# A change to a kernel

A Trainium2 kernel in raw Bass. Each change is traced through the code before it is run; then its result is given, and at the end why.

## The inputs

From the reference program:

~~~python
D_MODEL = 1024
BATCH = 1
SEQ = 1024
DEPTH = 1
CHUNK = 64
Q_BLOCK = 2 * CHUNK
N_META = 16
HEAD_DIM = 64
MIX_WIDTH = D_MODEL
ATTN_WIDTH = MIX_WIDTH // 2
CONV_WIDTH = MIX_WIDTH - ATTN_WIDTH
N_ATTN_HEADS = ATTN_WIDTH // HEAD_DIM
N_MIX_GROUPS = MIX_WIDTH // HEAD_DIM
CONV_K = 3
SPLIT_SIZES = (ATTN_WIDTH, ATTN_WIDTH, ATTN_WIDTH, N_ATTN_HEADS, CONV_WIDTH, CONV_WIDTH, CONV_WIDTH)
IN_WIDTH = sum(SPLIT_SIZES)
N_GROUPS = 4
EXPERTS_PER_GROUP = 8
N_EXPERTS = N_GROUPS * EXPERTS_PER_GROUP
TOP_K = 2
D_EXPERT = D_MODEL // 2
MOE_BLOCK = 128
EPS = 1e-6
kernel_name = "hymba_fox_shortconv_hmoe_block"
_drawn_inputs = setup_inputs
def setup_inputs(seed: int = 0) -> dict:
    key = jax.random.key(seed)
    ks = jax.random.split(key, 20)
    f32 = jnp.float32
    nrm = lambda k, shape, scale: jax.random.normal(k, shape, f32) * scale
    return {
        'x': nrm(ks[0], (BATCH, SEQ, D_MODEL), 1.0),
        'meta_tokens': nrm(ks[1], (N_META, D_MODEL), 1.0),
        'attn_norm': 1.0 + nrm(ks[2], (DEPTH, D_MODEL), 0.02),
        'w_in': nrm(ks[3], (DEPTH, D_MODEL, IN_WIDTH), D_MODEL ** -0.5),
        'b_forget': jax.random.uniform(ks[4], (DEPTH, N_ATTN_HEADS), f32, 1.0, 4.0),
        'conv_w': nrm(ks[5], (DEPTH, CONV_K, CONV_WIDTH), CONV_K ** -0.5),
        'mix_norm': 1.0 + nrm(ks[6], (DEPTH, MIX_WIDTH), 0.02),
        'w_out': nrm(ks[7], (DEPTH, MIX_WIDTH, D_MODEL), MIX_WIDTH ** -0.5),
        'ffn_norm': 1.0 + nrm(ks[8], (DEPTH, D_MODEL), 0.02),
        'w_router_group': nrm(ks[9], (DEPTH, D_MODEL, N_GROUPS), D_MODEL ** -0.5),
        'b_router_group': nrm(ks[10], (DEPTH, N_GROUPS), 0.01),
        'w_router_expert': nrm(ks[11], (DEPTH, D_MODEL, N_EXPERTS), D_MODEL ** -0.5),
        'b_router_expert': nrm(ks[12], (DEPTH, N_EXPERTS), 0.01),
        'w_gate': nrm(ks[13], (DEPTH, N_EXPERTS, D_MODEL, D_EXPERT), D_MODEL ** -0.5),
        'w_up': nrm(ks[14], (DEPTH, N_EXPERTS, D_MODEL, D_EXPERT), D_MODEL ** -0.5),
        'w_down': nrm(ks[15], (DEPTH, N_EXPERTS, D_EXPERT, D_MODEL), D_EXPERT ** -0.5),
        'final_norm': 1.0 + nrm(ks[16], (D_MODEL,), 0.02),
    }
def setup_inputs(seed=0):
    import zlib
    import numpy as np
    out = dict(_drawn_inputs(seed))
    spreads = {}
    factors = {'ffn_norm': 3.03, 'b_router_group': 6.559, 'b_router_expert': 6.368, 'final_norm': 2.858}
    for name, (base, spread) in spreads.items():
        noise = np.random.default_rng([zlib.crc32(name.encode()), seed]).standard_normal(out[name].shape)
        drawn = base * np.exp(spread * noise) if base else spread * noise
        out[name] = __import__('jax').numpy.asarray(drawn.astype(out[name].dtype))
    for name, factor in factors.items():
        out[name] = (out[name] * factor).astype(out[name].dtype)
    return out
~~~

## The kernel

This version passes the check below. Parts that the changes do not touch are left out, as marked.

~~~python
import concourse.bass as bass
from concourse import mybir
from contextlib import ExitStack, contextmanager
F32 = mybir.dt.float32
F32R = mybir.dt.float32r
BF16 = mybir.dt.bfloat16
I32 = mybir.dt.int32
ACT = mybir.ActivationFunctionType
ALU = mybir.AluOpType
AX = mybir.AxisListType
P = 128
SEQ, META, D = 1024, 16, 1024
L = SEQ + META
NT = SEQ // P
KD = D // P
# ... lines 16 to 19 left out
NG, EPG, NE, DE = 4, 8, 32, 512
# ... lines 21 to 23 left out
BLK = 96
OVB = 2 * SEQ // BLK // 2 * 2 + 2
NBLK = NE + OVB
UNITS, UNIT = 6, 2048
NB_LESS = SEQ // BLK
BANK = 512
# ... lines 30 to 47 left out
class Core:
    def __init__(self, nc, ctx):
        self.nc, self.ctx = nc, ctx
# ... lines 51 to 55 left out
    def semaphores(self):
        used = []
# ... lines 58 to 67 left out
    def sb(self, ctx, name, shape, dt):
        return ctx.enter_context(self.nc.sbuf_tensor(name, shape, dt))
    def ps(self, ctx, name, shape, dt=F32):
        return ctx.enter_context(self.nc.psum_tensor(name, shape, dt))
# ... lines 72 to 101 left out
def norm_and_transpose(c, nc, x, meta_tokens, attn_norm):
    with ExitStack() as ctx:
# ... lines 104 to 116 left out
        with nc.Block() as block:
# ... lines 118 to 130 left out
            def _(act):
# ... lines 132 to 145 left out
                def high(slot, n, m, col):
                    wait_apart(act, turned, n, passed)
                    nc.scalar.activation(c.zh[:, :, bass.ds(col, m)],
                                         pz[slot][:].rearrange("p (k t) -> p k t", t=P)[:, :, 0:m],
                                         ACT.Copy).then_inc(hi_done, 1)
# ... lines 151 to 165 left out
            def _(dve):
# ... lines 167 to 171 left out
                def low(slot, n, m, col):
                    dve.wait_ge(hi_done, n)
                    nc.vector.tensor_tensor(c.zl[:, :, bass.ds(col, m)],
                                            pz[slot][:].rearrange("p (k t) -> p k t", t=P)[:, :, 0:m],
                                            c.zh[:, :, bass.ds(col, m)].bitcast(F32), ALU.subtract).then_inc(lo_done, 1)
# ... lines 177 to 180 left out
                dve.sem_inc(scaled, 1)
                dve.sem_inc(lo_done, 1)
# ... lines 183 to 196 left out
            def _(pe):
# ... lines 198 to 203 left out
                pe.sem_inc(turned, 1)
# ... lines 205 to 209 left out
def three_passes(nc, out, xh, xl, wh, wl, first, last):
    nc.tensor.matmul(out, xh, wh, start=first, stop=False)
    nc.tensor.matmul(out, xh, wl, start=False, stop=False)
    return nc.tensor.matmul(out, xl, wh, start=False, stop=last)
PASSES = 3 * KD
def project(nc, c, outs, wh, wl, cols, m=P, a=0, b=PASSES):
    for n_pass in range(a, b):
        k = n_pass // 3
        w, z = ((wh, c.zh), (wh, c.zl), (wl, c.zh))[n_pass % 3]
        for out, (at, n) in zip(outs, cols):
            mm = nc.tensor.matmul(out, w[:, k, 0:m], z[:, k, at:at + n], start=n_pass == 0, stop=n_pass == PASSES - 1)
# ... lines 221 to 230 left out
def mixers(c, nc, w_in, b_forget, conv_w):
    GR = [tile_groups(i) for i in range(NT)] * 2
    STEPS = 2 * NT
    before = [sum(len(g) for g in GR[:s]) for s in range(STEPS + 1)]
# ... lines 235 to 244 left out
    with ExitStack() as ctx:
        raw = [c.sb(ctx, f"a_raw{s}", [P, KD, P], F32) for s in range(2)]
        wh = [c.sb(ctx, f"a_wh{t}", [P, KD, P], F32R) for t in range(2)]
        wl = [c.sb(ctx, f"a_wl{t}", [P, KD, P], F32R) for t in range(2)]
# ... lines 249 to 279 left out
        S = {n: c.sem("a_" + n) for n in names}
# ... lines 281 to 289 left out
        OUTS = [halves, banks(s3), banks(pj), banks(pj), banks(pj), halves, halves]
        COLS = [q_cols, CHUNKS, CHUNKS, CHUNKS, CHUNKS, q_cols, q_cols]
# ... lines 292 to 296 left out
        with nc.Block() as block:
# ... lines 298 to 328 left out
            def _(act):
                nc.scalar.preload_act_table_set(LN_AND_EXP)
                def split_high(i, t):
                    act.wait_ge(raw_in[t % 2], i * (16 * WT // 2) + 16 * (t // 2 + 1))
                    act.wait_ge(S["projected"], i * WT + (t + 1))
                    nc.scalar.activation(wh[t % 2][:], raw[t % 2][:], ACT.Copy).then_inc(S["split_hi"], 1)
                act.wait_ge(F["w_in"], 32)
                nc.scalar.activation(f_wh[:], f_w[:], ACT.Copy).then_inc(F["w_hi"], 1)
# ... lines 337 to 344 left out
                with act.Fori(0, PAIRS) as i:
# ... lines 346 to 356 left out
                    nc.scalar.activation(qs[upper, 1, :], pj[upper, 0:SEQ], ACT.Copy, scale=HD ** -0.5).then_inc(S["q_hi"], 1)
# ... lines 358 to 366 left out
                    nc.scalar.activation(in_chunks(o[:]), by_chunk(pj[:]), ACT.Copy).then_inc(S["v_copied"], 1)
# ... lines 368 to 376 left out
                    for s in range(STEPS + 2):
                        if s == 5:
                            projected(3)
                            nc.scalar.activation(in_chunks(cv[:]), by_chunk(pj[:]), ACT.Copy).then_inc(S["x_copied"], 1)
                            split(5)
                        if s >= 3 and s % 2 == 1:
# ... lines 383 to 385 left out
                            nc.scalar.activation(half[g % 2][own_half[h], :],
                                                 po[other_half[h], 0:2 * P],
                                                 ACT.Copy).then_inc(S["half_copied"], 1)
# ... lines 389 to 427 left out
            def _(dve):
                chain = Chain(dve, S["own"])
                link = chain.link
                dve.sem_inc(S["split_lo"], 2)
                dve.sem_inc(S["topped"], STEPS)
                dve.sem_inc(S["o_added"], 1)
                def split_low(i, t):
                    dve.wait_ge(S["split_hi"], i * WT + (t + 1))
                    nc.vector.tensor_tensor(wl[t % 2][:], raw[t % 2][:], wh[t % 2][:].bitcast(F32),
                                            ALU.subtract).then_inc(S["split_lo"], 1)
                link(nc.vector.memset(f_one, 1.0))
                dve.wait_ge(F["w_hi"], 1)
                nc.vector.tensor_tensor(f_wl[:], f_w[:], f_wh[:].bitcast(F32), ALU.subtract).then_inc(F["w_lo"], 1)
# ... lines 441 to 448 left out
                nc.vector.scalar_tensor_tensor(out=f_log, in0=f_y, scalar=0.0, in1=f_soft, op0=ALU.min,
                                               op1=ALU.subtract).then_inc(F["log_done"], 1)
                dve.wait_ge(F["log_done"], 1)
                nc.vector.tensor_tensor_scan(f_cum, f_one, f_log, 0.0, ALU.mult, ALU.subtract).then_inc(F["cum_done"], 1)
                dve.wait_ge(F["cum_done"], 1)
                dve.sem_inc(S["mixed"], 1)
                dve.wait_ge(S["taps_in"], 16 * TAPS * FT)
                with dve.Fori(0, PAIRS) as i:
# ... lines 457 to 462 left out
                    nc.vector.scalar_tensor_tensor(out=qs[lower, 1, :], in0=pj[upper, 0:SEQ], scalar=HD ** -0.5,
                                                   in1=qs[upper, 1, :].bitcast(F32), op0=ALU.mult,
                                                   op1=ALU.subtract).then_inc(S["q_lo"], 1)
                    split(2)
                    dve.wait_ge(S["k_hi"], i + 1)
                    for h in range(2):
                        f = own_half[h]
                        last = nc.vector.tensor_tensor(in_chunks(kl[f, :]), by_chunk(s3[f, :]),
# ... lines 471 to 475 left out
                    for h in range(2):
# ... lines 477 to 479 left out
                        last = nc.vector.tensor_tensor(v2[0:META, NT, h, g],
# ... lines 481 to 484 left out
                    for s in range(STEPS + 2):
# ... lines 486 to 489 left out
                        if s < STEPS:
# ... lines 491 to 496 left out
                            dve.sem_inc(S["passed"], 1)
                            link(nc.vector.tensor_tensor_reduce(tp[s % 2][:, 0:w], s3[:, 0:w], cb[:, 0:w], 1.0, NEG,
                                                                ALU.add, ALU.max, top[:, s:s + 1]))
                            nc.vector.tensor_scalar(ntop[:, s:s + 1], top[:, s:s + 1], -1.0, None,
                                                    ALU.mult).then_inc(S["topped"], 1)
                        if s >= 3 and s % 2 == 1:
# ... lines 503 to 506 left out
                            nc.vector.tensor_tensor(o[f, at:at + 2 * P], po[f, 0:2 * P],
                                                    half[g % 2][f, :], ALU.add).then_inc(S["o_added"], 1)
# ... lines 509 to 527 left out
                        if s == 9:
                            dve.wait_ge(S["x_copied"], i + 1)
                            dve.wait_ge(S["projected"], i * WT + 7)
                            nc.vector.tensor_tensor(in_chunks(u[:]), in_chunks(cv[:]), by_chunk(pj[:]),
                                                    ALU.mult).then_inc(S["u_done"], 1)
# ... lines 533 to 544 left out
                        if s == STEPS - 2:
                            dve.wait_ge(S["projected"], i * WT + 8)
                            nc.vector.tensor_tensor(cv[:, 0:SEQ], cv[:, 0:SEQ], pj[:, 0:SEQ], ALU.mult).then_inc(S["gated"], 1)
# ... lines 548 to 562 left out
                    nc.vector.tensor_tensor(o[:, BANK:SEQ], o[:, BANK:SEQ], pt[:], ALU.mult).then_inc(S["o_scaled"], 1)
# ... lines 564 to 569 left out
            def _(pe):
                pe.sem_inc(S["projected"], 2)
                def scores(s):
                    h, q = s // NT, s % NT
                    ps, w, f = s3, width(q), own_half[h]
                    pieces = [(a, min(BANK, w - a)) for a in range(0, w, BANK)]
                    for at, n in pieces:
                        nc.tensor.matmul(ps[:, at:at + n], qs[:, h, q * P:(q + 1) * P], kh[:, h, at:at + n],
                                         start=True, stop=False)
                        mm = nc.tensor.matmul(ps[:, at:at + n], qs[f, h, q * P:(q + 1) * P], kl[f, at:at + n],
                                              start=False, stop=True)
                        a = max(at, w - P)
                        if a < at + n:
                            mm = nc.tensor.matmul(ps[:, a:at + n], c.ident_bf[:], c.maskneg[:, a - (w - P):at + n - (w - P)],
                                                  start=False, stop=True, skip_group_check=True)
                    mm.then_inc(S["scored"], 1)
                def tile(i, t, a=0, b=PASSES):
                    if a == 0:
                        pe.wait_ge(S["split_lo"], i * WT + (t + 3))
                    mm = project(nc, c, OUTS[t], wh[t % 2], wl[t % 2], COLS[t], a=a, b=b)
                    if b == PASSES:
                        mm.then_inc(S["projected"], 1)
# ... lines 592 to 596 left out
                with pe.Fori(0, PAIRS) as i:
                    def average(sq, done):
                        for b in range(2):
                            mm = nc.tensor.matmul(s3[:, b * BANK:(b + 1) * BANK], c.blkavg[:],
                                                  sq[:, b * BANK:(b + 1) * BANK], start=True, stop=True)
                        mm.then_inc(S[done], 1)
# ... lines 603 to 624 left out
                    nc.tensor.transpose(s3[0:META, 2 * BANK:2 * BANK + P], o[:, 0:META], c.ident[:]).then_inc(S["v_turned"], 1)
                    for s in range(STEPS + 2):
# ... lines 627 to 636 left out
                        if s >= 3 and s % 2 == 1:
# ... lines 638 to 647 left out
                            nc.tensor.matmul(out, v2[0:META, NT, h, :], pth[0:META, NT, :], start=False, stop=False,
                                             skip_group_check=True)
                            nc.tensor.matmul(out, v2[0:META, NT, h, :], ptl[0:META, NT, :], start=False, stop=True,
                                             skip_group_check=True).then_inc(S["pv_done"], 1)
                        if 1 <= s <= STEPS:
                            r = s - 1
                            pe.wait_ge(S["probs"], i * STEPS + (r + 1))
                            for a, group in enumerate(GR[r]):
# ... lines 656 to 659 left out
                                for kt in group:
                                    if kt == "meta":
                                        pe.wait_ge(S["meta_kept"], i * NPV + (r + 1) // 2)
                                        for b, probs in enumerate((meta_probs[:], tp[1][:, 0:META])):
                                            mm = nc.tensor.transpose(pt[0:META, at + b * P:at + (b + 1) * P],
                                                                     probs, c.ident[:])
                                    else:
                                        mm = nc.tensor.transpose(pt[:, at:at + P],
# ... lines 668 to 670 left out
                                mm.then_inc(S["turned"], 1)
                                fill(parts[1 + a] if a < 2 else None)
                        elif s > STEPS:
                            pe.wait_ge(S["rden_done"], i + 1)
                            pe.wait_ge(S["pt_lo"], i * NGR + NGR)
                            for t in range(NT):
                                out = s3[:, 2 * BANK + t * P:2 * BANK + (t + 1) * P] if t < NT // 2 else \
                                    pt[:, (t - NT // 2) * P:(t - NT // 2 + 1) * P]
                                mm = nc.tensor.transpose(out, tp[0][:, t * P:(t + 1) * P], c.ident[:])
                            mm.then_inc(S["spread"], 1)
# ... lines 681 to 692 left out
def output_projection(c, nc, x, w_out, ffn_norm, w_rg, b_rg, w_re, b_re):
    NR = NG + NE
    SLOTS = 4
    with ExitStack() as ctx:
        raw = [c.sb(ctx, f"o_raw{s}", [P, D], F32) for s in range(SLOTS)]
        wh = c.sb(ctx, "o_wh", [P, KD, D], F32R)
        wl = c.sb(ctx, "o_wl", [P, KD, D], F32R)
# ... lines 700 to 712 left out
        S = {n: c.sem("o_" + n) for n in ("w_hi", "w_lo", "m_hi", "m_lo", "multiplied", "h2_done", "squared", "z2_done",
                                          "turned", "t_copied", "logits", "logits_out", "blanked", "own_a", "passed")}
# ... lines 715 to 728 left out
        with nc.Block() as block:
            @block.sync
            def _(sp):
# ... lines 732 to 746 left out
                def step(i, n, ahead):
                    if ahead:
                        sp.wait_ge(S["h2_done"], i * 2 + (n + 1))
                        sp.dma_start(xt[n][:], x[0, bass.ds(i * (2 * P) + (n + 2) * P, P), :]).then_inc(x_in[n], 16)
                    sp.wait_ge(S["z2_done"], i * 2 + (n + 1))
                    sp.dma_start(c.z2rows[bass.ds(i * (2 * P) + n * P, P), :], z2[n][:]).then_inc(stored[n], 16)
# ... lines 753 to 768 left out
            def _(act):
                nc.scalar.preload_act_table_set(LN_AND_EXP)
                chain = Chain(act, S["own_a"])
                def mix_high(i, n):
                    wait_apart(act, S["multiplied"], i * 2 + (n + 1), S["passed"])
                    nc.scalar.activation(mh[n % 2][:], mix_tile(i, n), ACT.Copy).then_inc(S["m_hi"], 1)
                def step(i, n, ahead):
# ... lines 776 to 786 left out
                    nc.scalar.activation(z2t[n][:], pz[:], ACT.Copy).then_inc(S["t_copied"], 1)
                for n in range(2):
                    mix_high(0, n)
                for k in range(KD):
                    act.wait_ge(raw_in[k % SLOTS], 16 * (k // SLOTS + 1))
                    nc.scalar.activation(wh[:, k, :], raw[k % SLOTS][:], ACT.Copy).then_inc(S["w_hi"], 1)
# ... lines 793 to 800 left out
            def _(dve):
                for n in range(2):
                    dve.sem_inc(stored[n], 16)
                def mix_low(i, n):
                    dve.wait_ge(S["m_hi"], i * 2 + (n + 1))
                    nc.vector.tensor_tensor(ml[n % 2][:], mix_tile(i, n), mh[n % 2][:].bitcast(F32),
                                            ALU.subtract).then_inc(S["m_lo"], 1)
                def step(i, n, ahead):
                    dve.wait_ge(S["multiplied"], i * 2 + (n + 3))
                    dve.wait_ge(x_in[n], i * 16 + 16)
                    nc.vector.tensor_tensor(mix_tile(i, n), three(xt[n]), three(ph[n]), ALU.add).then_inc(S["h2_done"], 1)
                    dve.wait_ge(S["squared"], i * 2 + (n + 1))
                    nc.vector.scalar_tensor_tensor(out=by_lane(z2[n]), in0=by_tile(mix_tile(i, n)), scalar=rs[:, n:n + 1],
                                                   in1=by_tile(three(gain)), op0=ALU.mult, op1=ALU.mult).then_inc(S["z2_done"], 1)
# ... lines 815 to 817 left out
                    nc.vector.tensor_tensor(c.logits[:, bass.ds(i * 2 + n, 1), :].rearrange("p o n -> p (o n)"),
                                            pl[:, n * P:n * P + NR], br[:], ALU.add).then_inc(S["logits_out"], 1)
                for n in range(2):
                    mix_low(0, n)
                for k in range(KD):
                    dve.wait_ge(S["w_hi"], k + 1)
                    nc.vector.tensor_tensor(wl[:, k, :], raw[k % SLOTS][:], wh[:, k, :].bitcast(F32),
                                            ALU.subtract).then_inc(S["w_lo"], 1)
# ... lines 826 to 832 left out
            def _(pe):
                pe.sem_inc(S["multiplied"], 2)
                pe.sem_inc(S["turned"], 2)
                pe.sem_inc(S["logits"], 2)
# ... lines 837 to 840 left out
                def step(i, n, ahead):
# ... lines 842 to 849 left out
                    for k in range(KD):
                        mm = nc.tensor.transpose(pz[:, k * P:(k + 1) * P], z2[n][:, k * P:(k + 1) * P], c.ident[:])
                    mm.then_inc(S["turned"], 1)
                    if ahead:
                        for k in range(KD):
                            mm = product(u, k, 1)
                        mm.then_inc(S["multiplied"], 1)
                    pe.wait_ge(S["t_copied"], i * 2 + (n + 2))
                    pe.wait_ge(S["logits_out"], i * 2 + (n + 1))
                    for k in range(KD):
                        mm = nc.tensor.matmul(pl[:, n * P:n * P + NR], z2t[n][:, k * P:(k + 1) * P], wr[:, k, :],
                                              start=k == 0, stop=k == KD - 1)
                    mm.then_inc(S["logits"], 1)
                pe.sem_inc(S["t_copied"], 1)
                pe.sem_inc(S["logits_out"], 1)
                pe.wait_ge(S["m_lo"], 1)
                for k in range(KD):
                    pe.wait_ge(S["w_lo"], k + 1)
                    for b in range(2):
                        mm = product(0, k, b)
                mm.then_inc(S["multiplied"], 1)
# ... lines 871 to 875 left out
def route(c, nc, w_gate, w_up, w_down):
    with ExitStack() as ctx:
# ... lines 878 to 889 left out
        both = f("both", [P, NT, NE], BF16)
# ... lines 891 to 898 left out
        r2, ovs, full, isov, shift, blk, row, slot = (
# ... lines 900 to 913 left out
        S = {n: c.sem("r_" + n) for n in ("made", "g_ready", "g_exp", "e_ready", "e_exp", "marked", "counted", "placed",
                                          "collected", "own")}
        tile4 = lambda ap: ap.rearrange("p t (g e) -> p t g e", e=EPG)
        with nc.Block() as block:
# ... lines 918 to 936 left out
            def _(pe):
# ... lines 938 to 942 left out
                for out, values in ((p_lane, token_lane), (p_tile, token_tile)):
                    for n in range(2 * NT):
                        mm = nc.tensor.matmul(out[0:BLK, 0:NBLK + 1], in_row[:, n, :], values[:, n, :], start=n == 0,
                                              stop=n == 2 * NT - 1)
                mm.then_inc(S["collected"], 1)
            @block.vector
            def _(dve):
# ... lines 950 to 966 left out
                V.tensor_tensor(gd[:], lg, wide(gmax[:], NG), ALU.subtract).then_inc(S["g_ready"], 1)
# ... lines 968 to 974 left out
                V.tensor_tensor(ediff[:], emax[1][:], emax[0][:], ALU.subtract).then_inc(S["e_ready"], 1)
                V.tensor_tensor(both[:], hot[0][:], hot[1][:], ALU.add).then_inc(S["marked"], 1)
# ... lines 977 to 995 left out
                for j in range(2):
# ... lines 997 to 1000 left out
                    link(V.tensor_reduce(ovs[:, j, :], pick[:], AX.X, ALU.add))
# ... lines 1002 to 1005 left out
                link(V.tensor_reduce(flat(full[:]), passes[:], AX.X, ALU.add))
                link(V.tensor_scalar(isov[:], full[:], 1.0, None, ALU.is_ge))
                link(V.tensor_tensor(shift[:], ovs[:], eidx[:], ALU.subtract))
                link(V.tensor_tensor(shift[:], shift[:], full[:], ALU.add))
                link(V.tensor_scalar(shift[:], shift[:], float(NE - 1), None, ALU.add))
                link(V.tensor_tensor(shift[:], shift[:], isov[:], ALU.mult))
                link(V.tensor_tensor(blk[:], eidx[:], shift[:], ALU.add))
                link(V.scalar_tensor_tensor(out=row[:], in0=full[:], scalar=-float(BLK), in1=r2[:], op0=ALU.mult, op1=ALU.add))
                link(V.tensor_tensor(in_row[:], along(row_f[:], BLK), spread(flat(row[:]), BLK), ALU.is_equal))
                link(V.tensor_tensor(in_block[:], along(block_f[:], NBLK + 1), spread(flat(blk[:]), NBLK + 1), ALU.is_equal))
                link(V.tensor_scalar(token_lane[:], in_block[:], lane[:, 0:1], None, ALU.mult))
                tiles = iota_e[:, 0:NT].rearrange("p (o t z) -> p o t z", o=1, z=1).to_broadcast([P, 2, NT, NBLK + 1])
                V.tensor_tensor(token_tile[:].rearrange("p (j t) b -> p j t b", j=2),
                                in_block[:].rearrange("p (j t) b -> p j t b", j=2), tiles, ALU.mult).then_inc(S["placed"], 1)
                link(V.scalar_tensor_tensor(out=slot[:], in0=blk[:], scalar=float(BLK), in1=row[:], op0=ALU.mult, op1=ALU.add))
                link(V.tensor_copy(c.slot_of[:].rearrange("p (j t) -> p j t", j=2), slot[:]))
                link(V.tensor_tensor(ovcmp[:], ovend[:].rearrange("p (o e) -> p o e", o=1).to_broadcast([P, OVB, NE]),
                                     iota_e[:, 0:OVB].rearrange("p (b o) -> p b o", o=1).to_broadcast([P, OVB, NE]), ALU.is_le))
                link(V.tensor_reduce(ove_f[:], ovcmp[:], AX.X, ALU.add))
                link(V.tensor_scalar(ove_f[:], ove_f[:], float(NE - 1), None, ALU.min))
                link(V.tensor_copy(c.over_expert[:, 1:1 + OVB], ove_f[0:1, :]))
                link(V.tensor_scalar(pairs_f[:], ovend[:, NE - 1:NE], 1.0, 0.5, ALU.add, ALU.mult))
                link(V.tensor_tensor(ovcmp[:, 0, 0:OVB // 2 + 1], pairs_f[:, 0:1].to_broadcast([P, OVB // 2 + 1]),
                                     iota_e[:, 1:OVB // 2 + 2], ALU.is_ge))
                link(V.tensor_reduce(pairs_f[:], ovcmp[:, 0, 0:OVB // 2 + 1], AX.X, ALU.add))
                link(V.tensor_copy(c.over_expert[:, 1 + OVB:2 + OVB], pairs_f[0:1, :]))
                dve.wait_ge(S["collected"], 1)
                link(V.tensor_copy(lanes[:], p_lane[0:BLK, 0:NBLK + 1]))
                link(V.scalar_tensor_tensor(out=c.row_tokens[:], in0=p_tile[0:BLK, 0:NBLK + 1], scalar=float(P),
                                            in1=lanes[:], op0=ALU.mult, op1=ALU.add))
# ... lines 1036 to 1042 stand in the diff
    RING = 4
    raw = c.raw
    with ExitStack() as ctx:
# ... lines 1046 to 1074 stand in the diff
            return {FIRST: GATE + UP, INNER: GATE + UP + DOWN, CLOSING: DOWN}[shift]
        def rounds(eng, step):
            def prologue():
                step(0, 0, 0, FIRST)
                step(0, 1, 1, INNER)
            def inner(i):
                for u in range(2):
                    step(i, u, i * 2 + u, INNER)
            if not dynamic:
                prologue()
                with eng.Fori(1, pairs) as i:
                    inner(i)
                step(pairs, 0, pairs * 2, CLOSING)
                return
            n = eng.value_load(c.over_expert[0:1, 1 + OVB:2 + OVB], min_val=0, max_val=OVB // 2)
            with eng.If(n > 0):
                prologue()
                with eng.If(n > 1):
                    with eng.Fori(1, n) as i:
                        inner(i)
                with eng.Else():
                    eng.nop()
                step(n, 0, n * 2, CLOSING)
# ... lines 1098 to 1101 left out
        def used(N, kind, shift=INNER):
            return N * UNITS + (RING + kind + shift + 1)
        def shift_of(N):
            return FIRST if isinstance(N, int) and N == 0 else INNER
        with nc.Block() as block:
            @block.sync
            def _(sp):
                def step(i, u, N, shift):
# ... lines 1110 to 1114 left out
                    for kind in kinds(shift):
                        j = kind + shift
                        if not dynamic and (shift == FIRST or (isinstance(N, int) and N == 1 and j < 2)):
                            continue
                        if not (shift == FIRST or (isinstance(N, int) and N == 1 and j < 2)):
                            sp.wait_ge(S["w_lo"], split(N, j - UNITS))
                        to, src = unit(raw[j], kind, behind if kind in DOWN else e, w_gate, w_up, w_down)
# ... lines 1122 to 1124 left out
            def _(pool):
                def gather(slot, column, n):
                    nc.gpsimd.tensor_copy(ids[slot][:], c.row_tokens[:, column]).then_inc(S["ids_ready"], 1)
                    wait_apart(pool, S["ids_ready"], n, S["passed"])
                    nc.gpsimd.indirect_dma_start(out=xg[slot][:], out_offset=None, in_=c.z2rows[:, :],
                                                 in_offset=bass.IndirectOffsetOnAxis(ap=ids[slot][:, 0:1], axis=0)
                                                 ).then_inc(gathered[slot], 16)
                def step(i, u, N, shift):
                    if shift == FIRST:
                        gather(0, slice(block0, block0 + 1), 1)
                    if shift == CLOSING:
                        pool.wait_ge(gathered[0], i * 16 + 16)
                        return
                    pool.wait_ge(S["x_turned"], N + 1)
                    gather(1 - u, bass.ds(N + (block0 + 1), 1), N + 2)
                rounds(pool, step)
            @block.scalar
            def _(act):
                def high(N, u, j):
                    s = (UNITS * u + j) % RING
                    act.wait_ge(raw_in[j], N * 16 + (16 if j >= 2 else 0))
                    act.wait_ge(S["unit_used"], N * UNITS + (j + 1))
# ... lines 1147 to 1153 stand in the diff
                    nc.scalar.activation(ys[u][:], py[:], ACT.Copy).then_inc(S["y_copied"], 1)
                    act.wait_ge(S["y_copied"], k + 2)
# ... lines 1156 to 1180 stand in the diff
                            wait_apart(act, stored[u], i * 16 + 16, S["passed"])
                act.sem_inc(S["w_hi"], 2)
                rounds(act, step)
            @block.vector
# ... lines 1185 to 1190 stand in the diff
                    dve.sem_inc(stored[u], 16)
                dve.sem_inc(S["y_copied"], 1)
                def low(N, u, j):
                    s = (UNITS * u + j) % RING
                    dve.wait_ge(S["w_hi"], N * UNITS + (j + 1))
# ... lines 1196 to 1232 stand in the diff
                    for t in range(KD):
                        at = t // 4 * BANK + t % 4 * BLK
                        mm = nc.tensor.transpose(px[:, at:at + BLK], xg[slot][:, t * P:(t + 1) * P], c.ident[0:BLK, 0:BLK])
                    mm.then_inc(S["x_turned"], 1)
                def into_hidden(N, u, out, both, shift):
                    for kind in both:
                        s = (UNITS * u + kind + shift) % RING
# ... lines 1240 to 1264 stand in the diff
                        pe.wait_ge(S["h_lo"], N + 1)
                        pe.wait_ge(S["y_copied"], N)
                        for kind in DOWN:
                            s = (UNITS * u + kind + shift) % RING
                            pe.wait_ge(S["w_lo"], split(N, kind + shift))
                            for b in range(2):
                                k = (kind - 4) * 2 + b
                                for half in range(2):
                                    n = slice(b * D + half * BANK, b * D + (half + 1) * BANK)
                                    mm = three_passes(nc, py[:, half * BANK:(half + 1) * BANK], hh[:, k * BLK:(k + 1) * BLK],
                                                      hl[:, k * BLK:(k + 1) * BLK], wh[s][:, n], wl[s][:, n], k == 0, k == 3)
                            mm.then_inc(S["unit_used"], 1)
                rounds(pe, step)
def combine(c, nc, final_norm, out):
    U = 4
    with ExitStack() as ctx:
        ids = [[c.sb(ctx, f"e_ids{u}{j}", [P, 1], I32) for j in range(2)] for u in range(U)]
        y = [[c.sb(ctx, f"e_y{u}{j}", [P, D], F32) for j in range(2)] for u in range(U)]
        acc = [c.sb(ctx, f"e_acc{u}", [P, D], F32) for u in range(U)]
# ... lines 1284 to 1286 left out
        S = {n: c.sem("e_" + n) for n in ("gain_in", "ids_ready", "summed", "rooted", "done", "own", "own_a", "passed")}
        y_in = [[c.lasting_sem(f"e_y_in{u}{j}") for j in range(2)] for u in range(U)]
        stored = [c.sem(f"e_stored{u}") for u in range(U)]
        flat = lambda ap: ap.rearrange("p (k t) -> p k t", k=KD)
        with nc.Block() as block:
            @block.gpsimd
            def _(pool):
                with pool.Fori(0, NT // U) as i:
                    for u in range(U):
                        pool.wait_ge(S["summed"], i * U + (u + 1))
                        for j in range(2):
                            nc.gpsimd.tensor_copy(ids[u][j][:], c.slot_of[:, bass.ds(i * U + (u + j * NT), 1)]
# ... lines 1299 to 1304 left out
            def _(sp):
                sp.dma_start(gain[:], final_norm[:].partition_broadcast(P)).then_inc(S["gain_in"], 16)
                with sp.Fori(0, NT // U) as i:
                    for u in range(U):
                        sp.wait_ge(S["done"], i * U + (U + u + 1))
                        sp.dma_start(out[0, bass.ds(i * (U * P) + u * P, P), :], res[u][:]).then_inc(stored[u], 16)
# ... lines 1311 to 1327 left out
            def _(dve):
                chain = Chain(dve, S["own"])
                dve.sem_inc(S["summed"], U)
                dve.sem_inc(S["done"], U)
                for u in range(U):
                    dve.sem_inc(stored[u], 16)
                dve.wait_ge(S["gain_in"], 16)
                def finish(i, u):
                    dve.wait_ge(S["rooted"], i * U + (u + 1))
                    nc.vector.scalar_tensor_tensor(out=res[u][:], in0=acc[u][:], scalar=rs[:, u:u + 1], in1=gain[:],
                                                   op0=ALU.mult, op1=ALU.mult).then_inc(S["done"], 1)
                with dve.Fori(0, NT // U) as i:
                    chain.enter(i, U)
                    for u in range(U):
# ... lines 1342 to 1348 left out
                        nc.vector.scalar_tensor_tensor(out=acc[u][:], in0=y[u][1][:], scalar=w[1], in1=acc[u][:],
                                                       op0=ALU.mult, op1=ALU.add).then_inc(S["summed"], 1)
# ... lines 1351 to 1358 left out
        c.ident = c.sb(ctx, "ident", [P, P], F32)
# ... lines 1360 to 1407 left out
~~~

## The check

Each version is built for the chip and then run in the instruction-level simulator with its race detector on. The run must end, and the outputs must be finite and agree with the reference within bounds. A version can fail by a data race, a semaphore race, a deadlock, NaN or inf, wrong values, a read of memory that it has not written, or a refusal by the build. The simulator fills memory that was never written with NaN and refuses most reads of bytes that still belong to an earlier tile.

## Change 1, to the kernel above

~~~diff
--- before.py
+++ after.py
@@ -1036,7 +1036,8 @@
 def unit(raw, j, e, w_gate, w_up, w_down):
     n, w = (DE, (w_gate, w_up)[j // 2]) if j < 4 else (D, w_down)
     half = UNIT // n
-    rows = w[0, bass.ds(e, 1), :, :].rearrange("o (p k) n -> p (o k) n", p=P)
+    order = "o (p k) n -> p (o k) n" if j < 4 else "o (k p) n -> p (o k) n"
+    rows = w[0, bass.ds(e, 1), :, :].rearrange(order, p=P)
     return raw[:].rearrange("p (k n) -> p k n", n=n), rows[:, (j % 2) * half:(j % 2 + 1) * half, :]
 def experts(c, nc, tag, pairs, block0, w_gate, w_up, w_down):
     dynamic = pairs is None
@@ -1046,29 +1047,35 @@
         wh = [c.sb(ctx, f"{tag}_wh{s}", [P, UNIT], F32R) for s in range(RING)]
         wl = [c.sb(ctx, f"{tag}_wl{s}", [P, UNIT], F32R) for s in range(RING)]
         xg = [c.sb(ctx, f"{tag}_xg{s}", [BLK, D], F32) for s in range(2)]
-        xh = [c.sb(ctx, f"{tag}_xh{s}", [P, KD * BLK], F32R) for s in range(2)]
-        xl = [c.sb(ctx, f"{tag}_xl{s}", [P, KD * BLK], F32R) for s in range(2)]
+        xs = [c.sb(ctx, f"{tag}_xs{s}", [P, KD, 2, BLK], F32R) for s in range(2)]
         ids = [c.sb(ctx, f"{tag}_ids{s}", [BLK, 1], I32) for s in range(2)]
-        act_g = c.sb(ctx, tag + "_act_g", [BLK, DE], F32)
-        hid = c.sb(ctx, tag + "_hid", [BLK, DE], F32)
+        act_g = c.sb(ctx, tag + "_act_g", [P, DE // P * BLK], F32)
+        hid = c.sb(ctx, tag + "_hid", [P, DE // P * BLK], F32)
         hh = c.sb(ctx, tag + "_hh", [P, DE // P * BLK], F32R)
         hl = c.sb(ctx, tag + "_hl", [P, DE // P * BLK], F32R)
         ys = [c.sb(ctx, f"{tag}_ys{s}", [BLK, D], F32) for s in range(2)]
-        pg = c.ps(ctx, tag + "_pg", [BLK, BANK])
-        pu = c.ps(ctx, tag + "_pu", [BLK, BANK])
+        pg = c.ps(ctx, tag + "_pg", [P, 2 * BANK])
+        pu = c.ps(ctx, tag + "_pu", [P, 2 * BANK])
         px = c.ps(ctx, tag + "_px", [P, D])
-        phid = c.ps(ctx, tag + "_phid", [P, BANK])
         py = c.ps(ctx, tag + "_py", [BLK, D])
         S = {n: c.sem(f"{tag}_{n}") for n in ("w_hi", "w_lo", "unit_used", "x_turned", "x_hi", "x_lo",
-                                              "silu_done", "h_done", "h_turned", "h_hi", "h_lo",
+                                              "g_summed", "silu_done", "u_summed", "h_done", "h_hi", "h_lo",
                                               "y_copied", "ids_ready", "passed")}
         raw_in = [c.sem(f"{tag}_raw_in{j}") for j in range(UNITS)] if dynamic else c.raw_in
         gathered = [c.lasting_sem(f"{tag}_gathered{s}") for s in range(2)]
         stored = [c.sem(f"{tag}_stored{s}") for s in range(2)]
-        def tiles4(ap):
-            return ap.rearrange("p (b n) -> p b n", n=4 * BLK)
+        MT = DE // P
+        def part(slot, lo):
+            return xs[slot][:].rearrange("p (b t) c n -> p b t c n", b=2)[:, :, :, lo, :]
         def banks4(ap):
-            return ap.rearrange("p (b n) -> p b n", n=BANK)[:, :, 0:4 * BLK]
+            return ap.rearrange("p (b n) -> p b n", n=BANK)[:, :, 0:4 * BLK].rearrange("p b (t n) -> p b t n", n=BLK)
+        def spot(m):
+            return m // 2 * BANK + m % 2 * (2 * BLK)
+        def sides(ps):
+            both = ps.rearrange("p (b n) -> p b n", n=BANK)[:, :, 0:4 * BLK].rearrange("p b (m c n) -> p b m c n", m=2, c=2)
+            return both[:, :, :, 0, :], both[:, :, :, 1, :]
+        def by_spot(buf):
+            return buf[:].rearrange("p (b m n) -> p b m n", b=2, m=2)
         FIRST, INNER, CLOSING = (2, 0, -4)
         GATE, UP, DOWN = (0, 1), (2, 3), (4, 5)
         def kinds(shift):
@@ -1147,7 +1154,7 @@
                     nc.scalar.activation(wh[s][:], raw[j][:], ACT.Copy).then_inc(S["w_hi"], 1)
                 def x_high(N, u):
                     act.wait_ge(S["x_turned"], N + 2)
-                    nc.scalar.activation(tiles4(xh[u][:]), banks4(px[:]), ACT.Copy).then_inc(S["x_hi"], 1)
+                    nc.scalar.activation(part(u, 0), banks4(px[:]), ACT.Copy).then_inc(S["x_hi"], 1)
                 def y_out(i, u, k, down):
                     act.wait_ge(S["unit_used"], down)
                     act.wait_ge(stored[u], i * 16 + 16)
@@ -1156,25 +1163,24 @@
                     act.dma_start(c.yrows[bass.ds(k * BLK + block0 * BLK, BLK), :], ys[u][:]).then_inc(stored[u], 16)
                 def step(i, u, N, shift):
                     if shift != CLOSING:
-                        for kind in GATE:
-                            high(N, u, kind + shift)
+                        high(N, u, GATE[0] + shift)
+                    if shift != FIRST:
+                        act.wait_ge(S["g_summed"], N + 1)
+                        nc.scalar.activation(act_g[:], act_g[:], ACT.Silu).then_inc(S["silu_done"], 1)
+                    if shift != CLOSING:
+                        high(N, u, GATE[1] + shift)
                         x_high(N, u)
                         for kind in UP:
                             high(N, u, kind + shift)
                     if not (isinstance(N, int) and N < 2):
                         y_out(i - 1, u, N - 2, used(N - 1, DOWN[1]))
                     if shift != FIRST:
+                        act.wait_ge(S["h_done"], N + 1)
+                        if not (isinstance(N, int) and N == 1):
+                            act.wait_ge(S["unit_used"], used(N - 1, DOWN[1]))
+                        nc.scalar.activation(hh[:], hid[:], ACT.Copy).then_inc(S["h_hi"], 1)
                         for kind in DOWN:
                             high(N, u, kind + shift)
-                    if shift != CLOSING:
-                        act.wait_ge(S["unit_used"], used(N, GATE[1], shift))
-                        act.wait_ge(S["h_done"], N + 1)
-                        nc.scalar.activation(act_g[:], pg[:], ACT.Silu).then_inc(S["silu_done"], 1)
-                    if shift != FIRST:
-                        act.wait_ge(S["h_turned"], N + 1)
-                        if not (isinstance(N, int) and N == 1):
-                            act.wait_ge(S["unit_used"], used(N - 1, DOWN[1]))
-                        nc.scalar.activation(hh[:], phid[:, 0:DE // P * BLK], ACT.Copy).then_inc(S["h_hi"], 1)
                     if shift == CLOSING:
                         y_out(i - 1, 1, N - 1, used(N, DOWN[1], shift))
                         for u in range(2):
@@ -1185,6 +1191,8 @@
             def _(dve):
                 dve.sem_inc(S["w_lo"], UNITS + 2)
                 dve.sem_inc(S["x_lo"], 1)
+                dve.sem_inc(S["g_summed"], 1)
+                dve.sem_inc(S["u_summed"], 1)
                 dve.sem_inc(S["h_done"], 1)
                 dve.sem_inc(S["h_lo"], 1)
                 for u in range(2):
@@ -1196,37 +1204,36 @@
                     nc.vector.tensor_tensor(wl[s][:], raw[j][:], wh[s][:].bitcast(F32), ALU.subtract).then_inc(S["w_lo"], 1)
                 def x_low(N, u):
                     dve.wait_ge(S["x_hi"], N + 1)
-                    nc.vector.tensor_tensor(tiles4(xl[u][:]), banks4(px[:]), tiles4(xh[u][:]).bitcast(F32),
-                                            ALU.subtract).then_inc(S["x_lo"], 1)
+                    nc.vector.tensor_tensor(part(u, 1), banks4(px[:]), part(u, 0).bitcast(F32), ALU.subtract).then_inc(S["x_lo"], 1)
                 def hidden(k):
-                    dve.wait_ge(S["silu_done"], k + 2)
                     dve.wait_ge(S["unit_used"], used(k, UP[1], shift_of(k)))
-                    dve.wait_ge(S["h_turned"], k + 1)
-                    nc.vector.tensor_tensor(hid[:].rearrange("q (k p) -> q p k", p=P),
-                                            act_g[:].rearrange("q (p k) -> q p k", p=P),
-                                            pu[:].rearrange("q (p k) -> q p k", p=P), ALU.mult).then_inc(S["h_done"], 1)
+                    nc.vector.tensor_tensor(by_spot(hid), *sides(pu[:]), ALU.add).then_inc(S["u_summed"], 1)
+                    dve.wait_ge(S["u_summed"], k + 2)
+                    dve.wait_ge(S["silu_done"], k + 1)
+                    nc.vector.tensor_tensor(hid[:], hid[:], act_g[:], ALU.mult).then_inc(S["h_done"], 1)
                 def step(i, u, N, shift):
                     if shift != CLOSING:
-                        for kind in GATE:
-                            low(N, u, kind + shift)
+                        low(N, u, GATE[0] + shift)
                     if shift != FIRST:
                         hidden(N - 1)
                     if shift != CLOSING:
+                        low(N, u, GATE[1] + shift)
                         x_low(N, u)
                         for kind in UP:
                             low(N, u, kind + shift)
                     if shift != FIRST:
+                        dve.wait_ge(S["h_hi"], N)
+                        nc.vector.tensor_tensor(hl[:], hid[:], hh[:].bitcast(F32), ALU.subtract).then_inc(S["h_lo"], 1)
                         for kind in DOWN:
                             low(N, u, kind + shift)
-                        dve.wait_ge(S["h_hi"], N)
-                        nc.vector.tensor_tensor(hl[:], phid[:, 0:DE // P * BLK], hh[:].bitcast(F32), ALU.subtract).then_inc(S["h_lo"], 1)
+                    if shift != CLOSING:
+                        dve.wait_ge(S["unit_used"], used(N, GATE[1], shift))
+                        nc.vector.tensor_tensor(by_spot(act_g), *sides(pg[:]), ALU.add).then_inc(S["g_summed"], 1)
                 rounds(dve, step)
             @block.tensor
             def _(pe):
                 pe.sem_inc(S["unit_used"], RING + 2)
                 pe.sem_inc(S["x_turned"], 1)
-                pe.sem_inc(S["h_turned"], 1)
-                pe.sem_inc(S["silu_done"], 1)
                 def turn_x(k, slot, arrived):
                     pe.wait_ge(gathered[slot], arrived)
                     pe.wait_ge(S["x_lo"], k + 1)
@@ -1240,25 +1247,22 @@
                         pe.wait_ge(S["w_lo"], split(N, kind + shift))
                         for b in range(4):
                             k = (kind % 2) * 4 + b
-                            n = slice(b * DE, (b + 1) * DE)
-                            mm = three_passes(nc, out[:], xh[u][:, k * BLK:(k + 1) * BLK], xl[u][:, k * BLK:(k + 1) * BLK],
-                                              wh[s][:, n], wl[s][:, n], k == 0, k == KD - 1)
+                            for m in range(MT):
+                                n = slice(b * DE + m * P, b * DE + (m + 1) * P)
+                                nc.tensor.matmul(out[:, spot(m):spot(m) + 2 * BLK], wh[s][:, n],
+                                                 xs[u][:, k, :, :].rearrange("p c n -> p (c n)"), start=k == 0, stop=False,
+                                                 skip_group_check=True)
+                                mm = nc.tensor.matmul(out[:, spot(m):spot(m) + BLK], wl[s][:, n], xs[u][:, k, 0, :],
+                                                      start=False, stop=k == KD - 1, skip_group_check=True)
                         mm.then_inc(S["unit_used"], 1)
                 def step(i, u, N, shift):
                     if shift == FIRST:
                         turn_x(0, 0, 16)
                     if shift != CLOSING:
                         pe.wait_ge(S["x_lo"], N + 2)
-                        pe.wait_ge(S["silu_done"], N + 1)
+                        pe.wait_ge(S["g_summed"], N + 1)
                         into_hidden(N, u, pg, GATE, shift)
-                    if shift != FIRST:
                         pe.wait_ge(S["h_done"], N + 1)
-                        pe.wait_ge(S["h_lo"], N)
-                        for t in range(DE // P):
-                            mm = nc.tensor.transpose(phid[:, t * BLK:(t + 1) * BLK], hid[:, t * P:(t + 1) * P],
-                                                     c.ident[0:BLK, 0:BLK])
-                        mm.then_inc(S["h_turned"], 1)
-                    if shift != CLOSING:
                         into_hidden(N, u, pu, UP, shift)
                         turn_x(N + 1, 1 - u, i * 16 + 16 * (u + 1))
                     if shift != FIRST:
~~~

### Trace

1. Hunks, in order.
- `unit`: w_down rows become `(k p)`.
- Buffers: `xs[s]` [P,8,2,96] replaces `xh`/`xl`; `act_g`, `hid` become [P,384]; `pg`, `pu` become two banks each; `phid` goes. Semaphores `g_summed`, `u_summed` come, `h_turned` goes. Helpers `part`, `spot`, `sides`, `by_spot` are added.
- ACT: `x_high` writes `part(u,0)`; Silu runs in place on `act_g`; `hh` copies `hid`.
- DVE: two new increments, `x_low` into `part(u,1)`, `hidden` sums `pu`, a sum of `pg` closes the step.
- PE: two initial increments and the hidden transposes go; `into_hidden` puts weights stationary, with four output tiles.

2. Does the w_down order match the new hidden layout? `spot(m)` tile m holds hidden units m*128+p on partition p, and `by_spot` stores it at columns m*96. In the down product, `hh[:, k*BLK:...]` is tile k, with weights from rows k*128+p. `unit` gives exactly that: kind 4 brings k=0,1 and kind 5 brings k=2,3, and PE uses `k = (kind - 4) * 2 + b`. They agree. Gate and up rows keep their old order, as does `x`.

3. Space and shapes. `xs` is 2*8*2*96*4 = 12288 bytes per partition, equal to the old `xh`+`xl`. `act_g` and `hid` shrink from 2048 to 1536 bytes. PSUM here is 2+2+2+2 = 8 banks, against 7 before; the printed lines name no other live PSUM tensor. Spots are 0, 192, 512, 704. Each 192-column output ends at 192, 384, 704, 896, so none crosses a bank. The wide matmul is lhsT [128,128], rhs [128,192], out [128,192]: legal.

4. Semaphores on the first trip (N=0, FIRST). PE: x_lo 1, then x_lo >= 2, g_summed >= 1 (initial 1), two gate units take `unit_used` from 6 to 8, h_done >= 1 (initial 1), two up units reach 10, then `turn_x(1)`. DVE waits used(0,1,2) = 8, sums `pg`, g_summed = 2. ACT's `x_high(0)` waits x_turned >= 2, reached by initial 1 plus the turn.

5. N=1, INNER. ACT: `high` j=0 waits 7, g_summed >= 2, Silu gives silu_done 1. DVE: `hidden(0)` waits used(0,3,2) = 10, u_summed 2 meets k+2 = 2, silu_done >= 1, h_done = 2. ACT then copies `hh` (h_hi 1), DVE makes `hl` (h_lo 2). PE: g_summed >= 2, gates to 12, h_done >= 2, ups to 14, h_lo >= 2, downs to 16. DVE's wait used(1,1,0) = 12 is met by the gates. ACT's `y_out` at N=2 waits used(1,5) = 16, met. No cycle appears.

6. Middle trip and CLOSING. At N=2, h_done >= 3 comes from `hidden(1)`, whose used(1,3,0) = 14 is already past. For pairs=1, CLOSING N=2 does two downs, 16 to 18; ACT's used(2,5,-4) = 18. The counts match.

7. Did the removed waits protect buffers? `pg` is rewritten only after g_summed; `pu` only after h_done, which follows the u sum. `act_g` is rewritten by DVE after its own multiply, which waited on silu_done. `hid` is rewritten after `hl`, which waited on h_hi, hence after ACT's read. `hh` waits on the preceding down `unit_used`; `hl` follows h_hi and inherits that. `xs[u]` is rewritten only after the next turn into `px`, which PE issues after the hidden products that read the old `xs[u]` and whose completion is waited upon. These stay ordered.

8. Can the new sums read PSUM legally? `nc.vector.tensor_tensor(by_spot(hid), *sides(pu[:]), ALU.add)` has both tensor inputs in `pu`, and the `act_g` sum has both in `pg`. The Trainium skill on PSUM states that a VectorE instruction may take at most one tensor input from PSUM; with two, the second reads as zeros and no error is reported. The second side is the wh·xl term, so that term would vanish on the chip. The passing code goes around this: `lanes` is copied out of `p_lane` before it meets `p_tile`, and `half` is copied before it meets `po`. Whether the builder refuses such an instruction is not shown. The loss alone is a low-part correction and could be small, though router-independent.

9. Do the accumulation groups survive? Bank 0 of `pg` holds m=0 (0..191) and m=1 (192..383), on the same 128 partitions. The loop has b outside and m inside, and each m issues `start=k == 0`. By hand, k=0:
- m=0 wide, start: the bank's bits clear, columns 0..191 written and their bits set; the wl matmul adds on 0..95.
- m=1 wide, start: the whole bank's bits clear again, those of 0..191 included; bits 192..383 set.

10. k=1, m=0, start=False: bits 0..191 are clear, so the wide matmul overwrites. The k=0 contribution of m=0, wh·xh included, is lost. Its bits are set again, so k=1..7 accumulate. For m=1 nothing clears later, so its sum is whole. Bank 1 behaves alike: m=2 loses k=0, m=3 is whole. The Trainium skill on PSUM says that a `first_mm` matmul clears bits over the whole 2 KiB bank in each written quadrant, and that a second open group's start makes the first overwrite its partial, silently.

11. Does anything close this? `skip_group_check=True` stands on these matmuls and sets no bits. No memset or re-seed lies between. The same happens in `pu`. So hidden units 0..127 and 256..383 of both gate and up lack one eighth of their 1024-term contraction, for every expert and token. This is an error of roughly a third of those pre-activations' spread, finite and far beyond rounding.

12. Could something else be met earlier? The unclosed possibility is a refusal of the two-PSUM-input add at build, on which the printed lines are silent. NaN is unlikely: every column read, 0..383 of each bank, is written. The counts exclude a deadlock and the orderings of step 7 show no race. The certain fault is the cleared written-bits, giving finite wrong hidden values; the zero-read second PSUM operand adds to it. The forecast is wrong values, with a build refusal as the runner-up.

Verdict before the run: it gives wrong values (chance of passing: 5 in 100).

### Result

The version was refused by the build.

~~~text
AssertionError: tensor_tensor: in0 and in1 cannot both be in PSUM; an instruction reads at most one non-scalar input from PSUM (copy one to SBUF first)
  line 1232, in _: rounds(dve, step)
  line 1091, in rounds: prologue()
  line 1085, in prologue: step(0, 0, 0, FIRST)
  line 1231, in step: nc.vector.tensor_tensor(by_spot(act_g), *sides(pg[:]), ALU.add).then_inc(S["g_summed"], 1)
~~~

## Trying a fix

Step 8 found it: line 1231 gives `tensor_tensor` both `sides(pg[:])` in PSUM; `hidden` repeats it with `pu`. A repair needs one PSUM input: a reduction over the two sides, without another semaphore. Steps 9 to 11's repeated `start` per bank needs mending too.

~~~diff
--- before.py
+++ after.py
@@ -1072,7 +1072,9 @@
         def spot(m):
             return m // 2 * BANK + m % 2 * (2 * BLK)
-        def sides(ps):
-            both = ps.rearrange("p (b n) -> p b n", n=BANK)[:, :, 0:4 * BLK].rearrange("p b (m c n) -> p b m c n", m=2, c=2)
-            return both[:, :, :, 0, :], both[:, :, :, 1, :]
+        def add_sides(buf, ps):
+            for b in range(2):
+                both = ps[:, b * BANK:b * BANK + 4 * BLK].rearrange("p (m c n) -> p m n c", m=2, c=2)
+                last = nc.vector.tensor_reduce(by_spot(buf)[:, b, :, :], both, AX.X, ALU.add)
+            return last
         def by_spot(buf):
             return buf[:].rearrange("p (b m n) -> p b m n", b=2, m=2)
@@ -1208,5 +1210,5 @@
                 def hidden(k):
                     dve.wait_ge(S["unit_used"], used(k, UP[1], shift_of(k)))
-                    nc.vector.tensor_tensor(by_spot(hid), *sides(pu[:]), ALU.add).then_inc(S["u_summed"], 1)
+                    add_sides(hid, pu[:]).then_inc(S["u_summed"], 1)
                     dve.wait_ge(S["u_summed"], k + 2)
                     dve.wait_ge(S["silu_done"], k + 1)
@@ -1229,5 +1231,5 @@
                     if shift != CLOSING:
                         dve.wait_ge(S["unit_used"], used(N, GATE[1], shift))
-                        nc.vector.tensor_tensor(by_spot(act_g), *sides(pg[:]), ALU.add).then_inc(S["g_summed"], 1)
+                        add_sides(act_g, pg[:]).then_inc(S["g_summed"], 1)
                 rounds(dve, step)
             @block.tensor
@@ -1251,5 +1253,6 @@
                                 n = slice(b * DE + m * P, b * DE + (m + 1) * P)
                                 nc.tensor.matmul(out[:, spot(m):spot(m) + 2 * BLK], wh[s][:, n],
-                                                 xs[u][:, k, :, :].rearrange("p c n -> p (c n)"), start=k == 0, stop=False,
+                                                 xs[u][:, k, :, :].rearrange("p c n -> p (c n)"),
+                                                 start=k == 0 and m % 2 == 0, stop=k == KD - 1,
                                                  skip_group_check=True)
                                 mm = nc.tensor.matmul(out[:, spot(m):spot(m) + BLK], wl[s][:, n], xs[u][:, k, 0, :],
~~~

Each reduction reads one PSUM operand, and the second one carries the increment, as other Vector loops here do. With `start` only at m = 0 and m = 2, the odd tiles find clear bits, overwrite once and then accumulate. `stop` now also reaches the xl columns. The counts are unchanged. The risks are the four-dimensional input of `tensor_reduce`, the narrow matmul after `stop`, and the matmul lines that the build had not yet reached. They weigh less than the two mended faults. Chance of passing: 77 in 100.

The patched version failed with a data race.

~~~text
RaceCondition: Single-core race (core 0)
WRITE(m_hid) without proper synchronization with prior op READ(m_hid) which is DVE instruction #655, but this WRITE is only synchronized with DVE instructions through #654.
Prior Instruction I-3804 : DVE TensorTensor wait:S[m_h_hi]>=1 out=[dt.float32r@m_hl_set:[[384, 128], [1, 384]]] in=[dt.float32@m_hid_set:[[384, 128], [1, 384]], dt.float32@m_hh_set:[[384, 128], [1, 384]]] op=AluOpType.subtract  update:S[m_h_lo]++1
Current Instruction I-3832 : DVE TensorReduce wait:S[m_unit_used]>=R[DVE_tmp_3829] out=[dt.float32@m_hid_set:[[384, 128], [1, 192]]] in=[dt.float32@m_pu_set:[[1024, 128], [192, 2], [1, 96], [96, 2]]] op=AluOpType.add axis=AxisListType.X 
~~~

### A second try, on top of the first

The build refusal is gone, and a race that it hid now shows. DVE instruction #655, I-3804, reads `m_hid` to make `hl`. I-3832, the `TensorReduce` in `hidden`, writes `m_hid` but is synchronized with DVE only through #654. `hidden(k)` waits for the up products, which PE issues before the previous trip's down products, so nothing it waits for covers the `hl` subtraction. Change 1's reuse of `hid` set this off; `h_lo` is k + 1 after that subtraction, so waiting for it closes the gap. The same slip stands at `act_g`: its reduction follows the multiply that reads it, with a wait only on the gate products. That needs `h_done` at N + 1. Both counts come from DVE's earlier instructions.

~~~diff
--- before.py
+++ after.py
@@ -1210,4 +1210,5 @@
                 def hidden(k):
                     dve.wait_ge(S["unit_used"], used(k, UP[1], shift_of(k)))
+                    dve.wait_ge(S["h_lo"], k + 1)
                     add_sides(hid, pu[:]).then_inc(S["u_summed"], 1)
                     dve.wait_ge(S["u_summed"], k + 2)
@@ -1231,4 +1232,5 @@
                     if shift != CLOSING:
                         dve.wait_ge(S["unit_used"], used(N, GATE[1], shift))
+                        dve.wait_ge(S["h_done"], N + 1)
                         add_sides(act_g, pg[:]).then_inc(S["g_summed"], 1)
                 rounds(dve, step)
~~~

The initial 1 of `h_lo` lets `hidden(0)` pass, and each later trip finds k + 1 from its own previous subtraction. `h_done` is 1 in the first step and N + 1 after `hidden(N - 1)`. Both increments precede their waits on DVE, so no deadlock arises. DVE's rewrites of `wl`, `hl` and `xs` pass through PE or ACT waits. What remains is a value fault that the race stopped the run from showing, chiefly in the shared-bank accumulation, which by hand comes out whole. Chance of passing: 86 in 100.

The patched version passed the check.

The run confirms the patched version under the simulator's check; it was not run on a chip. The patch cures both the refusal and the reported race, and keeps the wide matmuls. The second try was wrong to see the same slip at `act_g`. ACT makes `h_hi` N only after its wait for `h_done` at N + 1, and DVE waits for that `h_hi` before the `act_g` reduction, so the multiply's read was already covered and the `h_done` wait is redundant. The `h_lo` wait alone covers the read that the message names. No run tested the `start` change or the `h_done` wait alone. "as other Vector loops here do" rests partly on left-out lines: they hide the increment after `last = nc.vector.tensor_tensor(...)`. Each sum now takes two instructions. The printed lines show no further place to mend.

## Why change 1 failed

The rule that decides the build is that a VectorE instruction may take at most one tensor input from PSUM; the Trainium skill's PSUM page gives the same limit. Before the change it held here because Silu brought the gate values into SBUF, so `hidden` multiplied `act_g` by `pu`.

The race has its own rule: the detector does not take the queue order of two DVE instructions as protection when the later one overwrites what the earlier one reads. A wait or an explicit drain must cover the read. Before the change PE's transposes read `hid`, and `hidden` waited for them through `h_turned`; `act_g` passed between ACT and DVE under `silu_done` and `h_done`.

The trace in hindsight. Step 8 found the right instruction and rule, then left the refusal open: "Whether the builder refuses such an instruction is not shown". Step 12 ranked it below the cleared written-bits. A refusal comes before any execution and counts as a failure. The printed kernel avoids two PSUM inputs, as step 8 itself saw with `lanes` and `half`.

Step 7 was wrong to end with "These stay ordered", because `hid` is not. It took the place of the rewrite after DVE's own read as enough, and named no wait that covers that read. The run of the first try reported exactly that. Step 12 repeated the error when it said that "the orderings of step 7 show no race". For `act_g` step 7 was right that the order holds, though it did not name the `h_hi` wait that covers the multiply.

The fault of steps 9 to 11 follows from the code and the skill's bit rule, but no run showed it, because the first try mended it together with the refusal. The patched version has one start per bank. The semaphore counts of steps 4 to 6 recount correctly.

To carry over. When a change gives a VectorE instruction two tensor inputs, list the memory of each; two in PSUM is a build refusal and precedes any fault that needs the kernel to run. Then, for each buffer that one engine both reads and later rewrites, name the wait or explicit drain that covers the read; queue order alone did not satisfy the race detector. The wait may cover the read through another engine, as the `h_hi` wait does for `act_g`, and then no further wait is needed.
